# A change to a kernel

A Trainium2 kernel in raw Bass. Each change is traced through the code before it is run; then its result is given, and at the end why.

## The inputs

From the reference program:

~~~python
D_MODEL = 1024
BATCH = 1
SEQ = 1024
DEPTH = 1
CTX_LEN = 256
GRID_W = 64
D_MIX = D_MODEL
D_GMLP = D_MIX // 2
G_A = 4
GA_DIM = D_GMLP // G_A
CHUNK_A = 2 * GRID_W
D_MLSTM = D_MIX - D_GMLP
H_B = 4
HV = D_MLSTM // H_B
HK = HV // 2
D_QK = H_B * HK
CONV_W = 3
CHUNK_B = 128
N_GATES = 4 * H_B
D_IN = 2 * D_GMLP + 2 * D_QK + 2 * D_MLSTM + N_GATES
D_FF = 4 * D_MODEL
ALPHA = (2 * DEPTH) ** 0.25
BETA = (8 * DEPTH) ** -0.25
LN_EPS = 1e-5
_first_inputs = first_inputs
_narrow_inputs = first_inputs
DEPTH_2 = 2
HEAD_DIM = 64
ROT_DIM = HEAD_DIM // 4
ROPE_THETA = 500000.0
BLOCK = 128
NORM_EPS = 1e-6
RWKV_HEADS = 6
RWKV_WIDTH = RWKV_HEADS * HEAD_DIM
DECAY_RANK = 64
ICL_RANK = 64
GN_EPS = 64e-5
DECAY_SCALE = math.exp(-0.5)
DSA_HEADS = 4
DSA_WIDTH = DSA_HEADS * HEAD_DIM
IDX_HEADS = 8
IDX_DIM = 32
IDX_ROT_DIM = IDX_DIM // 4
DSA_TOPK = 256
DIL_WINDOWS = (128, 512, 2048)
DIL_RATES = (1, 4, 16)
DIL_GROUPS = 3
DIL_HEADS_PER_GROUP = 2
PLE_DIM = 256
def setup_inputs(seed=0):
    out = dict(first_inputs(seed))
    for name, value in second_inputs(seed + 1).items():
        if name != "x":
            out[name + "_2"] = value
    return out
def setup_inputs(seed=0):
    import zlib
    import numpy as np
    out = dict(_drawn_inputs(seed))
    spreads = {}
    factors = {'norm_g_2': 8.0,
     'rwkv_w_up_2': 200.0,
     'rwkv_a0_2': 8.0,
     'rwkv_a_up_2': 4.734,
     'rwkv_k_k_2': 200.0,
     'rwkv_k_a_2': 8.0,
     'rwkv_r_k_2': 5.496,
     'rwkv_ln_g_2': 200.0,
     'rwkv_ln_b_2': 200.0,
     'ple_norm_g_2': 200.0,
     'p_2': 57.995,
     'rwkv_w0_2': 39.774,
     'ple_w_gate_2': 64.0,
     'ple_w_proj_2': 58.278}
    for name, (base, spread) in spreads.items():
        noise = np.random.default_rng([zlib.crc32(name.encode()), seed]).standard_normal(out[name].shape)
        drawn = base * np.exp(spread * noise) if base else spread * noise
        out[name] = __import__('jax').numpy.asarray(drawn.astype(out[name].dtype))
    for name, factor in factors.items():
        out[name] = (out[name] * factor).astype(out[name].dtype)
    return out
~~~

## The kernel

This version passes the check below. Parts that the changes do not touch are left out, as marked.

~~~python
from collections import Counter
from contextlib import ExitStack
import math
import numpy as np
from itertools import chain, islice
import concourse.bass as bass
from concourse import mybir
F32 = mybir.dt.float32
U8 = mybir.dt.uint8
BF16 = mybir.dt.bfloat16
ALU = mybir.AluOpType
ACT = mybir.ActivationFunctionType
# ... lines 13 to 18 left out
NT = SEQ // P
# ... lines 20 to 24 left out
G_A, GA = 4, 128
# ... lines 26 to 33 left out
START = 0
# ... lines 35 to 101 left out
def front(nc, A, hT, hC, W):
    NA, NCH, G = NT + NTC, 4, 4
# ... lines 104 to 272 left out
def mlstm_in(nc, A, S, hT, hC, WO):
# ... lines 274 to 278 left out
    CHUNKS = ZIN_CHUNKS
# ... lines 280 to 288 left out
    with Phase(nc, "zin") as ph:
# ... lines 290 to 305 left out
        names = ("const_in made evicted padded convd qk_ready gated expd logd lf_ready cum_made cum_ready step diag_a kr_turned kr_ready arow "
                 "diag_g ea_ready ea_exp grow scores gmask wexp weighted kw_ready num_made own_made num_out own_out zeroed z2_zero vstep "
                 "ada_made part_out ada_summed row_out")
        (const_in, made, evicted, padded, convd, qk_ready, gated, expd, logd, lf_ready, cum_made, cum_ready, step, diag_a, kr_turned, kr_ready,
# ... lines 310 to 324 left out
        with ph.block() as block:
            @block.sync
            def _(sp):
# ... lines 328 to 352 left out
                for r, (c, n) in enumerate(ROUNDS):
                    if r in FIRST[1:5]:
                        sp.wait_ge(made, START + r)
# ... lines 356 to 387 left out
            def _(pe):
                hs = lambda n, k: hC[:, k, n * P:(n + 1) * P] if n < NTC else hT[:, k, (n - NTC) * P:(n - NTC + 1) * P]
                def round_(r):
# ... lines 391 to 404 left out
                    mm.then_inc(made, 1)
# ... lines 406 to 423 left out
                def first(j):
                    n = TILES[j]
                    if j == 0:
                        pe.wait_ge(qk_ready, START + 2)
# ... lines 428 to 440 left out
                def second(j):
# ... lines 442 to 448 left out
                    pe.wait_ge(qk_ready, START + 4)
# ... lines 450 to 490 left out
            def _(act):
                def take(r):
# ... lines 493 to 496 left out
                    act.wait_ge(made, START + r + 1)
# ... lines 498 to 509 left out
                def silu(q):
# ... lines 511 to 517 left out
                    ins.then_inc(qk_ready, 1)
# ... lines 519 to 694 left out
    row = lambda q: S["mod"][0, q * D:(q + 1) * D]
# ... lines 696 to 829 left out
def mid(nc, A, S, ph, W, M, hT, Z):
    row = lambda q: S["mod"][0, q * D:(q + 1) * D]
    NG = G_A
# ... lines 833 to 860 left out
    with ph.block() as block:
# ... lines 862 to 1087 left out
        def _(pe):
            def mix(n):
# ... lines 1090 to 1092 left out
                for q in range(NG):
# ... lines 1094 to 1134 left out
    row = lambda q: S["mod"][0, q * D:(q + 1) * D]
# ... lines 1136 to 1150 left out
        sums = ph.sb("sums", [P, 2, 3, COL])
# ... lines 1152 to 1160 left out
        bk = ph.ps("bk", [P, 8, COL])
# ... lines 1162 to 1660 left out
HD = 64
# ... lines 1662 to 1665 left out
RWH = RW // HD
# ... lines 1667 to 1671 left out
DSA_H = 4
# ... lines 1673 to 1679 left out
    row = lambda n: rows_to_all(A[f"rwkv_{n}_2"][l])
    V, at = {}, 0
# ... lines 1682 to 1694 left out
    V, at = {}, 0
# ... lines 1696 to 1795 left out
def rwkv(nc, A, S, l, hT, Z, L, W, ph):
    NG = 3
    LV = 5
    with ph:
# ... lines 1800 to 1807 left out
        xT = ph.sb("xT", [P, NG, 4, P])
        mT = ph.sb("mT", [P, 2, RWH, 4, HD])
        Tb = ph.sb("Tb", [P, 2, NG, 2, 2, HD])
        PS = ph.sb("PS", [P, RWH, HD])
# ... lines 1812 to 1814 left out
        bk = ph.ps("bk", [P, 8, 512])
# ... lines 1816 to 1826 left out
        K = NG * LV
        pairs = lambda ap: ap.rearrange("p (m t) -> p m t", t=P)
        half = lambda c: (slice(64 * c, 64 * c + 64), slice(64 * (1 - c), 64 * (1 - c) + 64))
        col = lambda h: slice(h * HD, (h + 1) * HD)
        part = lambda m, q: zc[:, m % 4, q * RW:(q + 1) * RW]
        blocks = lambda ap: ap.rearrange("p (m t) -> p m t", t=HD)
        both = (slice(0, 64), slice(64, 128))
        T_of = lambda n, h, pr: Tb[pr, n % 2, h // 2, 0, h % 2, :]
        TT_of = lambda n, h, pr: Tb[pr, n % 2, h // 2, 1, h % 2, :]
        with ph.block() as block:
# ... lines 1837 to 1860 left out
            def _(gp):
# ... lines 1862 to 1877 left out
                gp.wait_ge(t_made, START + K * NT)
# ... lines 1879 to 1885 left out
            def _(dve):
# ... lines 1887 to 1928 left out
                def scaled(m):
                    b = m % 2
                    dve.wait_ge(f_ready, START + m + 1)
                    dve.wait_ge(turned, START + NG * m)
# ... lines 1933 to 1940 left out
                def mask(n, h):
# ... lines 1942 to 1944 left out
                    dve.tensor_tensor(mT[:, n % 2, h, :, :], blocks(bk[:, (3, 0, 1, 2, 3, 0)[h], 0:4 * HD]), masks[:, :, :], ALU.mult).then_inc(masked, 1)
                def first_pairs(n, g):
                    L = mT[:, n % 2, 2 * g:2 * g + 2, 0, :]
# ... lines 1948 to 1950 left out
                def take_P(n, k):
                    q, g = divmod(k, NG)
                    dve.wait_ge(p_made, START + n * K + k + 1)
                    dve.tensor_tensor(PS[:, 2 * g:2 * g + 2, :], blocks(bk[:, k % 2, 0:2 * HD]), bc_mid(levels[:, q, :], 2),
# ... lines 1955 to 1973 left out
                for n in range(NT + 1):
# ... lines 1975 to 1986 left out
                    if n == NT:
                        dve.wait_ge(L["dil_const"], START + 2 * DMA)
                        dve.wait_ge(L["dil_in"][0][0], START + 2 * dil_n_in(0) * DMA)
                        dve.wait_ge(turned, START + NG * NT)
                        dil_rope(dve, Z, rope_step, 0, 0, rope_tmp[0]).then_inc(L["roped"][0], 1)
                    if n <= NT:
                        rest = side(n)
                        if n < NT:
                            for k in range(K):
# ... lines 1996 to 2002 left out
            def _(act):
# ... lines 2004 to 2028 left out
                def turn_in(n, q):
                    act.wait_ge(turned, START + NG * n + q + 1)
# ... lines 2031 to 2054 left out
                def take_first(n, g):
                    act.wait_ge(T_turned, START + NG * n + g + 1)
                    act.activation(Tb[:, n % 2, g, 0, :, :], blocks(bk[:, 1 + g, 0:2 * HD]), ACT.Copy).then_inc(t_out, 1)
                def take_T(n, k):
                    g = k % NG
                    act.wait_ge(t_made, START + n * K + k + 1)
                    if k < K - NG:
# ... lines 2062 to 2071 left out
                        yield from take_S(n - 1, 0)
                        yield
                        yield
                        yield from take_S(n - 1, 1)
                        yield from take_y(n - 1)
                for n in range(NT + 1):
                    if n + 1 < NT:
                        low(n + 1)
                    if n < NT:
                        for q in range(NG):
                            turn_in(n, q)
                    if 1 <= n <= NT:
                        take_dv(n - 1)
                    if n + 1 < NT:
                        tanhs(n + 1)
                    if 1 <= n <= NT:
                        take_uw(n - 1)
                    if n + 1 < NT:
                        sums(n + 1)
                    if n <= NT:
                        rest = side(n)
                        if n < NT:
                            for g in range(NG):
                                take_first(n, g)
                            for k in range(K):
                                take_T(n, k)
                                if k >= 3:
                                    next(rest, None)
                        for _ in rest:
                            pass
            @block.tensor
            def _(pe):
                def turn_low(m):
                    pe.wait_ge(in_[m % 4], START + (m // 4 + 1) * 2 * DMA)
                    if m >= 1:
                        pe.wait_ge(cums_out, START + m)
                    if m >= 3:
                        pe.wait_ge(y_read, START + m - 2)
                    pe.transpose(bk[:, 7, 0:P], zc[:, m % 4, 4 * RW:4 * RW + P], ident[:, :]).then_inc(wd_turned, 1)
                def low(m):
                    pe.wait_ge(wdT_ready, START + m + 1)
                    if m >= 3:
                        pe.wait_ge(S_ready, START + 2 * (m - 2))
                    for q in range(2):
                        pr = slice(64 * q, 64 * q + 64)
                        mm = pe.matmul(bk[:, 5 + q, 0:RW], wdT[pr, :], ups[pr, :], start=True, stop=True)
                    mm.then_inc(lowrank, 1)
                def sums(m):
                    pe.wait_ge(sig, START + m + 1)
                    pe.matmul(bk[:, 7, 0:RW], tri[:, :], la[:, 0, :], start=True, stop=True)
                    pe.matmul(bk[:, 4, 0:RW], blk[:, :], la[:, 0, :], start=True, stop=True).then_inc(cums, 1)
                def turns(n):
                    pe.wait_ge(x4_ready, START + n + 1)
                    pe.wait_ge(t_out, START + (K + NG) * n)
                    for q in range(NG):
                        for m in range(4):
                            mm = pe.transpose(bk[:, q, m * P:(m + 1) * P], x4[:, m, q * P:(q + 1) * P], ident[:, :])
                        mm.then_inc(turned, 1)
                def score(n, g):
                    banks = ((3, 0), (1, 2), (3, 0))[g]
                    if g < 2:
                        pe.wait_ge(xT_ready, START + NG * n + (1, 3)[g])
                    else:
                        pe.wait_ge(masked, START + RWH * n + 2)
                    for q in range(2):
                        for po in both:
                            for pr, bank in zip(both, banks):
                                mm = pe.matmul(bk[po, bank, q * P:(q + 1) * P], xT[pr, g, 2 + q, po], xT[pr, g, 0:2, po], start=True, stop=True)
                                if q and po is both[1]:
                                    mm.then_inc(scores, 1)
                def turn_first(n, g):
                    pe.wait_ge(TT_first, START + NG * n + g + 1)
                    pe.wait_ge(masked, START + RWH * n + 3 + g)
                    for h in range(2):
                        for pr in both:
                            mm = pe.matmul(bk[pr, 1 + g, col(h)], Tb[pr, n % 2, g, 1, h, :], id64[pr, :], start=True, stop=True)
                    mm.then_inc(T_turned, 1)
                def make_P(n, k):
                    g = k % NG
                    pe.wait_ge(t_out, START + (K + NG) * n + k + 1)
                    if k == 0:
                        pe.wait_ge(masked, START + RWH * (n + 1))
                    for h in range(2):
                        for pr in both:
                            mm = pe.matmul(bk[pr, k % 2, col(h)], mT[pr, n % 2, 2 * g + h, 0, :], T_of(n, 2 * g + h, pr), start=True, stop=True)
                    mm.then_inc(p_made, 1)
                def make_T(n, k):
                    g = k % NG
                    pe.wait_ge(p_out, START + n * K + k + 1)
                    if k >= 2:
                        pe.wait_ge(t_out, START + (K + NG) * n + NG + k - 1)
                    for h in range(2):
                        if k < K - NG:
                            for pr in both:
                                pe.matmul(bk[pr, 2 + k % 2, col(h)], TT_of(n, 2 * g + h, pr), PS[pr, 2 * g + h, :], start=True, stop=True)
                        for pr in both:
                            mm = pe.matmul(bk[pr, 2 + k % 2, col(2 + h)], PS[pr, 2 * g + h, :], TT_of(n, 2 * g + h, pr), start=True, stop=True)
                    mm.then_inc(t_made, 1)
                def values(n):
                    v = heads(part(n, 2))
                    if n >= 1:
                        pe.wait_ge(r2_ready, START + n)
                    for h in range(RWH):
                        for pr in both:
                            mm = pe.matmul(bk[pr, 4, col(h)], mT[pr, n % 2, h, 2, :], v[pr, h, :], start=True, stop=True)
                    mm.then_inc(dv_made, 1)
                def solved(n):
                    pe.wait_ge(dv_ready, START + n + 1)
                    pe.wait_ge(t_out, START + (K + NG) * (n + 1))
                    if n + 2 < NT:
                        pe.wait_ge(pre, START + n + 3)
                    else:
                        pe.wait_ge(S_ready, START + 2 * n)
                    for h in range(RWH):
                        for pr in both:
                            mm = pe.matmul(bk[pr, 5 + h // 3, (h % 3) * P:(h % 3 + 1) * P], TT_of(n, h, pr), wv[pr, n % 3, h, :], start=True, stop=True)
                    mm.then_inc(uw_made, 1)
                def outputs(n):
                    v = heads(part(n, 2))
                    pe.wait_ge(uw_ready, START + n + 1)
                    if n + 2 < NT:
                        pe.wait_ge(cums_out, START + n + 3)
                    else:
                        pe.wait_ge(y_read, START + n)
                    for h in range(RWH):
                        for pr in both:
                            pe.matmul(bk[pr, 7, col(h)], mT[pr, n % 2, h, 1, :], uw[pr, h, 0:HD], start=h == 0, stop=False, skip_group_check=True)
                        for pr in both:
                            pe.matmul(bk[pr, 7, col(h)], mT[pr, n % 2, h, 3, :], v[pr, h, :], start=False, stop=False, skip_group_check=True)
                def chunks(n, hs):
                    v = heads(part(n, 2))
                    for h in hs:
                        at = col(h)
                        for pr, po in (half(0), half(1)):
                            pe.matmul(bk[pr, 4, at], uw[pr, h, HD:P], mT[pr, n % 2, h, 1, :], start=True, stop=False)
                            pe.matmul(bk[po, 6, at], be[pr, n % 3, at], uw[pr, h, 0:HD], start=h == 0, stop=False, skip_group_check=True)
                        for pr, po in (half(0), half(1)):
                            pe.matmul(bk[pr, 4, at], rf[pr, n % 3, at], ident[pr, pr], start=False, stop=True)
                            pe.matmul(bk[po, 6, at], ke[pr, n % 3, at], v[pr, h, :], start=False, stop=False, skip_group_check=True)
                        for pr, po in (half(0), half(1)):
                            mm = pe.matmul(bk[pr, 5, at], uw[pr, h, HD:P], be[pr, n % 3, at], start=True, stop=True)
                    if hs[-1] == RWH - 1:
                        mm.then_inc(last_made, 1)
                def carry(n, c):
                    pr, po = half(c)
                    if c == 0:
                        pe.wait_ge(r2_ready, START + n + 1)
                        pe.wait_ge(tr_ready, START + n + 1)
                    if n or c:
                        pe.wait_ge(S_ready, START + 2 * n + c)
                    for h in range(RWH):
                        pe.matmul(bk[pr, 7, col(h)], r2[pr, col(h)], St[pr, col(h)], start=False, stop=h == RWH - 1, skip_group_check=True)
                        mm = pe.matmul(bk[po, 6, col(h)], tr[pr, col(h)], St[pr, col(h)], start=False, stop=h == RWH - 1, skip_group_check=True)
                    mm.then_inc(S_made, 1)
                def tail(n):
                    outputs(n)
                    yield
                    for hs in ((0, 1), (2, 3), (4, 5)):
                        chunks(n, hs)
                        yield
                    yield
                    yield
                    yield
                    carry(n, 0)
                    yield
                    yield
                    yield
                    carry(n, 1)
                    yield
                pe.wait_ge(first_in, START + N_FIRST * DMA)
                pe.wait_ge(zeroed, START + 1)
                for n in range(NT + 1):
                    ahead, behind = n + 1 < NT, n >= 1
                    if ahead:
                        turn_low(n + 1)
                    if n < NT:
                        turns(n)
                    if ahead:
                        low(n + 1)
                    if behind:
# ... lines 2252 to 2262 left out
                    if n < NT:
                        for g in range(NG):
                            turn_first(n, g)
                        make_P(n, 0)
                        for k in range(K):
                            if k + 1 < K:
# ... lines 2269 to 2320 left out
def dsa_attend(nc, A, S, l_, hT, Z, L_, B, sc, rph):
    NM = NT * DSA_H
    R = rwkv_constants(A, l_, L_["early"])
    with Phase(nc, "datt") as ph:
# ... lines 2325 to 2330 left out
        nm, l = ph.sb("nm", [P, NM]), ph.sb("l", [P, NM])
# ... lines 2332 to 2336 left out
        ones_set, step, gstep, made, masked, expd, turned, pT_ready, o_made, inv_ready, o_read, row_done, chosen, mask_ready = (
            ph.sem(n) for n in ("ones_set step gstep made masked expd turned pT_ready o_made inv_ready o_read row_done chosen "
# ... lines 2339 to 2342 left out
        for m in range(NM):
# ... lines 2344 to 2348 left out
        with ph.block() as block:
# ... lines 2350 to 2363 left out
            def _(pe):
# ... lines 2365 to 2367 left out
                def scores(m):
# ... lines 2369 to 2376 left out
                    mm.then_inc(made, 1)
# ... lines 2378 to 2405 left out
                for m in range(NM):
                    if m + 2 < NM:
# ... lines 2408 to 2442 left out
            def _(dve):
# ... lines 2444 to 2465 left out
                def attend(m):
# ... lines 2467 to 2469 left out
                    dve.wait_ge(made, START + m + 1)
# ... lines 2471 to 2490 left out
                for m in range(NM):
# ... lines 2492 to 2503 left out
            def _(act):
# ... lines 2505 to 2516 left out
                for m in range(NM):
                    if m + 1 < NM:
# ... lines 2519 to 2530 left out
    v = rows.rearrange("(j n m) c -> m j n c", n=NT, m=2)
    return [(slice(64 * m, 64 * m + 64), slice(0, NT), v[m]) for m in range(2)]
def dil_buffers(Z):
    room = Z["room"]
    return carve(room, 0, [3 * NT, 6, HD]).rearrange("p (g n) h c -> p g n h c", g=3), carve(room, 9216, [3, 2 * P]), carve(room, 9984, [3 * NT, 2, 8])
def dil_constants(sp, A, Z, L):
    z, masks, cs = dil_buffers(Z)
    sp.dma_start(cs[:, :, :, :], A["rope_dil"]).then_inc(L["dil_const"], DMA)
    sp.dma_start(masks[:, :, :], A["dil_masks"]).then_inc(L["dil_const"], DMA)
def dil_rows(sp, S, Z, L, gi):
    z = dil_buffers(Z)[0]
    for q in range(3):
        c = DIL0 + 384 * q + P * gi
        for pr, ns, src in dil_views(S["z2"][1:SEQ + 1, :][:, c:c + P], gi):
            sp.dma_start(z[pr, gi, ns, 2 * q:2 * q + 2, :].rearrange("p n h c -> p n (h c)"), src).then_inc(L["dil_in"][gi][q // 2], DMA)
def dil_n_in(gi):
    return 1 if RATES[gi] == 1 else 2
def dil_rope(eng, Z, sem, done, gi, tm):
    z, masks, cs = dil_buffers(Z)
    x = z[:, gi, :, 0:4, :]
    x1, x2 = x[:, :, :, 0:8], x[:, :, :, 8:16]
    cos, sin = (cs[:, gi * NT:(gi + 1) * NT, q, :].unsqueeze(2).to_broadcast([P, NT, 4, 8]) for q in range(2))
    eng.tensor_tensor(tm[:, 0], x1, cos, ALU.mult)
    eng.tensor_tensor(tm[:, 1], x2, sin, ALU.mult)
    eng.tensor_tensor(tm[:, 2], x2, cos, ALU.mult)
    eng.tensor_tensor(tm[:, 3], x1, sin, ALU.mult).then_inc(sem, 1)
    eng.wait_ge(sem, START + done + 1)
    eng.tensor_tensor(x1, tm[:, 0], tm[:, 1], ALU.subtract)
    return eng.tensor_tensor(x2, tm[:, 2], tm[:, 3], ALU.add)
def dilated(nc, A, S, l, Z, L, W):
    NG = 3
    with Phase(nc, "dil") as ph:
        z, masks, cs = dil_buffers(Z)
        ident = L["ident"]
        qk = carve(L["spare"], 0, [2, 2, NT, P])
        att = carve(L["early"], 0, [4, 2, 2 * P])
        pT = carve(L["spare"], 4096, [2, 4, P])
        o = carve(L["spare"], 5120, [NG, NT, P + 4])
        pa = ph.ps("pa", [P, 2, 2, 512])
        pq = ph.ps("pq", [P, 2, 2, P])
        pt = ph.ps("pt", [P, 2, 4, P])
        po = ph.ps("po", [P, 512])
        turned_qk, qk_ready = (ph.sem(n) for n in "turned_qk qk_ready".split())
        roped = L["roped"]
        made, masked, expd, turned_p, pT_ready, o_made, o_out, stored = (
            ph.sem(n) for n in "made masked expd turned_p pT_ready o_made o_out stored".split())
        const_in, in_ = L["dil_const"], L["dil_in"]
        NM = NG * NT
        has_prev = lambda m: (m // NT == 0 and m > 0) or (m // NT == 1 and m % 2 == 1)
        wide = lambda m: 2 * P if has_prev(m) else P
        n_in = lambda gi: len(dil_views(S["y2"], gi))
        y3 = S["y3"].rearrange("t b c -> t (b c)")
        with ph.block() as block:
            @block.sync
            def _(sp):
                for k, (dst, src) in enumerate(((W["out"], A["w_out_2"][l]), (W["gate"], A["ple_w_gate_2"][l]))):
                    for c in (0, COL):
                        sp.dma_start(dst[:, :, c:c + COL], src[:, c:c + COL].rearrange("(k p) n -> p k n", p=P)).then_inc(W["loaded"][k], DMA)
                n_stores = 0
                for gi in range(NG):
                    sp.wait_ge(o_out, START + (gi + 1) * NT)
                    for pr, ns, dst in dil_views(y3[:, gi * (P + 4):(gi + 1) * (P + 4)], gi):
                        sp.dma_start(dst, o[pr, gi, ns, :]).then_inc(stored, DMA)
                        n_stores += 1
                sp.wait_ge(stored, START + n_stores * DMA)
            @block.vector
            def _(dve):
                def take_scores(m):
                    mk = masks[:, 0, :] if has_prev(m) else masks[:, 2 if m // NT == 2 else 1, P:]
                    a, w = m % 4, wide(m)
                    dve.wait_ge(made, START + m + 1)
                    if m >= 4:
                        dve.wait_ge(turned_p, START + m - 3)
                    gi, n = divmod(m, NT)
                    for h in range(2):
                        ins = dve.tensor_tensor_reduce(att[:, a, h, 0:w], pa[:, m % 2, h, 0:w], mk, -float(HD) ** -0.5, BIG, ALU.add, ALU.min,
                                                       o[:, gi, n, P + h:P + h + 1])
                    ins.then_inc(masked, 1)
                def take_o(m):
                    gi, n = divmod(m, NT)
                    dve.wait_ge(o_made, START + m + 1)
                    dve.wait_ge(expd, START + m + 1)
                    dve.tensor_copy(o[:, gi, n, 0:P], po[:, 0:P]).then_inc(o_out, 1)
                dve.wait_ge(const_in, START + 2 * DMA)
                for j in range(4):
                    dve.wait_ge(L["y1_stored"][j], START + NT // 4 * DMA)
                for m in range(-2, NM):
                    if m + 2 < NM:
                        take_scores(m + 2)
                    if m >= 1:
                        take_o(m - 1)
                take_o(NM - 1)
            @block.scalar
            def _(act):
                def take_qk(j):
                    gi, n = divmod(2 * j, NT)
                    act.wait_ge(turned_qk, START + j + 1)
                    if gi == 2:
                        act.wait_ge(made, START + NT)
                    act.activation(qk[:, gi % 2, :, n:n + 2, :], pq[:, :, :, :].rearrange("p n q t -> p q n t"), ACT.Copy).then_inc(qk_ready, 1)
                def exps(m):
                    gi, n = divmod(m, NT)
                    w = wide(m)
                    act.wait_ge(masked, START + m + 1)
                    for h in range(2):
                        ins = act.activation(att[:, m % 4, h, 0:w], att[:, m % 4, h, 0:w], ACT.Exp, scale=-1.0, bias=o[:, gi, n, P + h:P + h + 1],
                                             accum_out=o[:, gi, n, P + 2 + h:P + 3 + h])
                    ins.then_inc(expd, 1)
                def take_pT(m):
                    k = wide(m) // P
                    act.wait_ge(turned_p, START + m + 1)
                    if m >= 2:
                        act.wait_ge(o_made, START + m - 1)
                    act.activation(pT[:, m % 2, 0:2 * k, :], pt[:, m % 2, 0:2 * k, :], ACT.Copy).then_inc(pT_ready, 1)
                take_qk(0)
                take_qk(1)
                for m in range(-1, NM):
                    if m + 1 < NM:
                        exps(m + 1)
                    if m >= 0:
                        take_pT(m)
                    if m >= 0 and m % 2 == 0 and m // 2 + 2 < NM // 2:
                        take_qk(m // 2 + 2)
            @block.tensor
            def _(pe):
                def turn_qk(j):
                    gi, n = divmod(2 * j, NT)
                    pe.wait_ge(roped[gi], START + 1)
                    if j >= 1:
                        pe.wait_ge(qk_ready, START + j)
                    for i in range(2):
                        for q in range(2):
                            mm = pe.transpose(pq[:, i, q, :], z[:, gi, n + i, 2 * q:2 * q + 2, :].rearrange("p h c -> p (h c)"), ident[:, :])
                    mm.then_inc(turned_qk, 1)
                def scores(m):
                    gi, n = divmod(m, NT)
                    pe.wait_ge(qk_ready, START + m // 2 + 1)
                    if m >= 2:
                        pe.wait_ge(masked, START + m - 1)
                    first = n - 1 if has_prev(m) else n
                    for h in range(2):
                        pr = slice(64 * h, 64 * h + 64)
                        mm = pe.matmul(pa[:, m % 2, h, 0:wide(m)], qk[pr, gi % 2, 0, n, :],
                                       qk[pr, gi % 2, 1, first:n + 1, :].rearrange("p n t -> p (n t)"), start=True, stop=True)
                    mm.then_inc(made, 1)
                def turn_p(m):
                    k = wide(m) // P
                    pe.wait_ge(expd, START + m + 1)
                    if m >= 2:
                        pe.wait_ge(pT_ready, START + m - 1)
                    for h in range(2):
                        for b in range(k):
                            mm = pe.transpose(pt[:, m % 2, k * h + b, :], att[:, m % 4, h, b * P:(b + 1) * P], ident[:, :])
                    mm.then_inc(turned_p, 1)
                def values(m):
                    gi, n = divmod(m, NT)
                    k = wide(m) // P
                    pe.wait_ge(in_[gi][1], START + n_in(gi) * DMA)
                    pe.wait_ge(pT_ready, START + m + 1)
                    if m >= 1:
                        pe.wait_ge(o_out, START + m)
                    for h in range(2):
                        for b in range(k):
                            mm = pe.matmul(po[:, h * HD:(h + 1) * HD], pT[:, m % 2, k * h + b, :], z[:, gi, n + 1 - k + b, 4 + h, :],
                                           start=b == 0, stop=b == k - 1)
                    mm.then_inc(o_made, 1)
                pe.wait_ge(const_in, START + 2 * DMA)
                turn_qk(0)
                scores(0)
                turn_qk(1)
                scores(1)
                for m in range(NM):
                    if m % 2 == 0 and m // 2 + 2 < NM // 2:
                        turn_qk(m // 2 + 2)
                    if m + 2 < NM:
                        scores(m + 2)
                    turn_p(m)
                    if m >= 1:
                        values(m - 1)
                values(NM - 1)
def tail(nc, A, S, l, ph, W, hT, Z, L, out):
    last = out is not None
    ident = L["ident"]
    g, ln = carve(L["early"], 0, [2, D]), carve(L["early"], 2 * D, [2, RW])
    y1, vg, yc = carve(L["spare"], 0, [2, RW + RWH]), carve(L["spare"], 780, [2, 2, RW]), carve(L["spare"], 2316, [2, RW])
    m6, v6 = ph.sb("m6", [P, RWH]), ph.sb("v6", [P, 2, RWH])
    yd = carve(L["spare"], 3084, [NT, 3, P + 4])
    ml = yd[:, :, :, P:P + 4]
    mn, ew, sm = ph.sb("mn", [P, NT, 2]), ph.sb("ew", [P, NT, 3, 2]), ph.sb("sm", [P, NT, 2])
    le = ph.sb("le", [P, NT, 3, 2])
    yr, gd = carve(L["spare"], 6252, [2, D]), ph.sb("gd", [P, 2, RW])
    room = Z["room"]
    yT, xT = (carve(room, q * 2 * D, [2, KC, P]) for q in range(2))
    x = carve(room, 4 * D, [4, D])
    sg, xa = room[:, 8 * D:9 * D], room[:, 9 * D:10 * D]
    xb = carve(L["spare"], 8300, [D])
    junk = ph.sb("junk", [P, D], BF16)
    ss = ph.sb("ss", [P, 2, NT])
    tr, wo, wg, wp = (ph.ps(n, [P, 2, COL]) for n in ("tr", "wo", "wg", "wp"))
    ln_in, g_in, ml_in = (ph.sem(n) for n in ("ln_in", "g_in", "ml_in"))
    y_in, x_in = [ph.sem("y_in0"), ph.sem("y_in1")], [ph.sem(f"x_in{k}") for k in range(4)]
    stored = [ph.sem(f"stored{k}") for k in range(4)]
    names = "mstep exped mix_ready scaled_y merged turned taken_a taken_v proj_made projected wo_made x1_half x1_ready sq1 var1 sd1 rs1 xa_ready".split()
    mstep, exped, mix_ready, scaled_y, merged, turned, taken_a, taken_v, proj_made, projected, wo_made, x1_half, x1_ready, sq1, var1, sd1, rs1, xa_ready = (
        ph.sem(n) for n in names)
    names = "wg_made sigmoid gated x2_ready sq2 var2 sd2 rs2 xb_ready".split()
# ... lines 2737 to 3051 left out
def win2(nc, A, S, l, hT, Z, L, B, sc):
    CHUNKS = WIN_CHUNKS
# ... lines 3054 to 3058 left out
    G, LOW, R, K = (next(i for i, c in enumerate(CHUNKS) if c[0] == n) for n in ("g", "low", "r", "k"))
# ... lines 3060 to 3062 left out
    with Phase(nc, "win2") as ph:
# ... lines 3064 to 3075 left out
        (const_in, mu_in, made, evicted, roped, turned, placed, scored, relu, summed, ranged, rstep, zp_in, gstep, dstep, g_shifted, d_shifted, shaped, n6_ready,
         root, kk_ready) = (ph.sem(n) for n in ("const_in mu_in made evicted roped turned placed scored relu summed ranged rstep zp_in gstep dstep "
# ... lines 3078 to 3091 left out
        with ph.block() as block:
            @block.sync
            def _(sp):
                def load(i):
                    if i >= 2:
                        sp.wait_ge(made, START + (i - 1) * NT)
# ... lines 3098 to 3141 left out
            def _(pe):
                def half(i, t, q0):
# ... lines 3144 to 3151 left out
                    if q0 > 0:
                        mm.then_inc(made, 1)
# ... lines 3154 to 3190 left out
            def _(act):
                def evict(i, t):
# ... lines 3193 to 3195 left out
                    act.wait_ge(made, START + u + 1)
# ... lines 3197 to 3254 left out
            def _(dve):
# ... lines 3256 to 3302 left out
                shift(dve, K, dstep, ON_POOL, d_shifted)
                dve.wait_ge(d_shifted, START + 1)
                dve.tensor_tensor(kk[:, :, :], ot[:, slot(K), :, 0:RW], bc_mid(k_k[:, :], NT), ALU.mult).then_inc(dstep, 1)
# ... lines 3306 to 3346 left out
    same = s // CH == t // CH
# ... lines 3348 to 3367 left out
    orders = []
# ... lines 3369 to 3407 left out
~~~

## The check

Each version is built for the chip and then run in the instruction-level simulator with its race detector on. The run must end, and the outputs must be finite and agree with the reference within bounds. A version can fail by a data race, a semaphore race, a deadlock, NaN or inf, wrong values, a read of memory that it has not written, or a refusal by the build. The simulator fills memory that was never written with NaN and refuses most reads of bytes that still belong to an earlier tile.

## Change 1, to the kernel above

~~~diff
--- before.py
+++ after.py
@@ -2152,20 +2152,25 @@
                     if k == 0:
                         pe.wait_ge(masked, START + RWH * (n + 1))
                     for h in range(2):
-                        for pr in both:
-                            mm = pe.matmul(bk[pr, k % 2, col(h)], mT[pr, n % 2, 2 * g + h, 0, :], T_of(n, 2 * g + h, pr), start=True, stop=True)
+                        for pr, away in ((both[0], both[1]), (both[1], both[0])):
+                            out = away if h and k >= NG else pr
+                            mm = pe.matmul(bk[out, k % 2, col(h)], mT[pr, n % 2, 2 * g + h, 0, :], T_of(n, 2 * g + h, pr), start=True, stop=True)
                     mm.then_inc(p_made, 1)
                 def make_T(n, k):
                     g = k % NG
                     pe.wait_ge(p_out, START + n * K + k + 1)
                     if k >= 2:
                         pe.wait_ge(t_out, START + (K + NG) * n + NG + k - 1)
+                    if k < K - NG:
+                        for h in range(2):
+                            for pr, away in ((both[0], both[1]), (both[1], both[0])):
+                                at = away if h and k >= NG else pr
+                                pe.matmul(bk[pr, 2 + k % 2, col(h)], TT_of(n, 2 * g + h, at), PS[at, 2 * g + h, :], start=True, stop=True)
                     for h in range(2):
-                        if k < K - NG:
-                            for pr in both:
-                                pe.matmul(bk[pr, 2 + k % 2, col(h)], TT_of(n, 2 * g + h, pr), PS[pr, 2 * g + h, :], start=True, stop=True)
-                        for pr in both:
-                            mm = pe.matmul(bk[pr, 2 + k % 2, col(2 + h)], PS[pr, 2 * g + h, :], TT_of(n, 2 * g + h, pr), start=True, stop=True)
+                        for pr, away in ((both[0], both[1]), (both[1], both[0])):
+                            at = away if h and k >= NG else pr
+                            out = away if h and k < K - NG else pr
+                            mm = pe.matmul(bk[out, 2 + k % 2, col(2 + h)], PS[at, 2 * g + h, :], TT_of(n, 2 * g + h, at), start=True, stop=True)
                     mm.then_inc(t_made, 1)
                 def values(n):
                     v = heads(part(n, 2))
~~~

### Trace

1. Hunks, in order.
- make_P: for `h and k >= NG` the output half becomes `away`. It touches bank `k % 2`, columns `col(1)`. Operands and `p_made` stay.
- make_T, first product: moved into its own loop ahead of the second, operands taken at `at`. Bank `2 + k % 2`, columns `col(h)`.
- make_T, second product: operands at `at`, output half `away` for `h and k < K - NG`. Same bank, columns `col(2 + h)`. The `t_made` increment stays last.

Constants: NG=3, LV=5, K=15, K-NG=12. `both` is A=0:64 and B=64:128.

2. Does each half still multiply matching data for h=1? The h=0 case has no swap.
- k=0..2: P_A goes to A. T_A is `matmul(bk[A...], TT_of(A), PS[A])`, at A. TT_A is made from A operands and written to B. After take_T, T[A]=T_A and TT[B]=TT_A.
- k=3..11, middle trip k=7 (g=1): make_P reads mT[A] and T[A], writes B, so PS[B]=P_A. make_T with pr=A has at=B: TT[B]=TT_A and PS[B]=P_A, so T_A lands in A and TT_A in B. The layout holds.
- k=12..14: P_A lands in B, no T product, TT reads B and writes `out = pr` = A. `solved` reads `TT_of(n, h, pr)`, so TT_A is back in place.

The algebra closes, provided the level mask has the same rows in both halves. The lines that fill `levels` are left out.

3. Is any word unwritten when the evictors read it? take_P reads `bk[:, k % 2, 0:2 * HD]`. Make_P writes A and B for both h: 4 blocks, all 128 partitions. make_T for k<12 writes four columns blocks times two halves, 8 matmuls. For k>=12 it writes `col(2)` and `col(3)` on both halves, as before. The footprint is unchanged, so nothing new is unwritten.

4. Do the counts move? `mm.then_inc(p_made, 1)` remains one per k, on the last of four matmuls. `t_made` is one per k, on the second product's last matmul, and matmuls complete in program order by the Trainium skill's TensorE page. gp's `t_made, START + K * NT` is still met. DVE and ACT wait for `n * K + k + 1` on the respective counters. Semaphores close.

5. Are old readers finished before a bank is reused? make_T(k) for k>=2 waits `t_out` at `NG + k - 1` within the block, which is take_T(k-2), the previous reader of bank `2 + k % 2`. make_T(k) waits `p_out` for take_P(k) before reading PS. Both evictors handle both halves, so swapping halves does not bypass either wait. The exact make_P/make_T interleaving has lines left out, but the diff does not change it.

6. Are operands legal? lhsT and rhs both start at `pr` in make_P and both at `at` in make_T, 64 rows each. Outputs start at partition 0 or 64, with 64 columns. Row tile from the operands and column tile from the output give (0,64) or (64,0), which the passing `chunks` also forms through `bk[po, 6, at]`. Each product has `start=True, stop=True` and is complete in one matmul, so cleared written bits lose no partial sum.

7. May matmuls from different row tiles now meet in one bank and quadrant? Run make_P(n,3), bank 1:
- h=0: rows A to A; rows B to B.
- h=1: rows A to B; rows B to A.

The second writes partitions 64:128 of bank 1 from row tile 64. The third writes partitions 64:128 of bank 1 from row tile 0. Columns are 0:64 and 64:128, but both are in the same 2 KiB bank. No wait stands between them; all four follow the one `t_out` wait. Before the change, rows A always wrote A and rows B wrote B, hence disjoint quadrants.

The Trainium skill's PSUM page says different row tiles cannot access one bank at the same time and software must synchronize them; two such writes of one tiling mode into one bank × quadrant raise the collision, measured at four or more columns. Here there are 64. Program-order start and completion does not close this: the TensorE page has matmuls on separate tiles overlapping.

8. Does make_T meet it earlier? At k=0, bank 2: the T products are A→A, B→B, A→A, B→B. The second product's h=0 gives A→A, B→B, then h=1 gives A→B and B→A. Again B→B is followed directly by A→B in bank 2, no wait between. So the first meeting is already make_T(0,0). At k=3, T has B→B, B→A, A→B, with A→B after B→B in bank 3 and no wait. For k=12, TT h=0 is A→A, B→B, then h=1 has at=B, out=A: rows B to A close behind rows A to A in bank 2.

9. Could a different bank separate them, as elsewhere? `score` uses `for pr, bank in zip(both, banks)`, so each row half has its own bank. `low` uses `5 + q`. In `chunks` bank 6 takes rows A only to B and rows B only to A, and bank 4 takes pr to pr. Those keep one row tile per bank and quadrant within the burst. The changed lines use one bank index, `2 + k % 2` or `k % 2`, for all mappings; nothing separates them.

10. Weighing: values, counts and footprints come out right on the printed lines. The fault is the unsynchronized pair of PE writes from row tiles 0 and 64 into one bank and quadrant, first in make_T(0,0), then make_P(0,3) and every later round. The forecast is a PSUM bank conflict. The doubt that remains is whether the detector flags two matmuls on the same queue.

Verdict before the run: it fails with a data race (chance of passing: 24 in 100).

### Result

The version failed with a data race.

~~~text
PsumBankConflict: PSUM bank conflict (core 0): PE WRITE(rwkv_bk) and the earlier PE WRITE(rwkv_bk) both use PSUM bank 2, partitions 64-95, and nothing orders them: the earlier instruction is PE instruction #3982 and engine PE is only synchronized with PE instructions through #3972. PSUM collision: two Tensor Engine matmuls from different row tiles (stationary operands at SBUF partitions 64 and 0, tiling mode 64x64) write the same PSUM bank quadrant (partitions 64-127 and 64-127) without ordering. The PE array runs different row tiles of one tiling mode concurrently; on trn2 this is NRT error 1004 (PSUM_COLLISION) at 4 or more fp32 columns per matmul and silently wrong sums at 1-2 columns.
Prior Instruction I-13404 :  PE Matmult out=[dt.float32@rwkv_bk_set+263296:[[4096, 64], [1, 64]]] in=[dt.float32@rwkv_Tb_set+98432:[[1536, 64], [1, 64]], dt.float32@rwkv_PS_set+24576:[[384, 64], [1, 64]]] start_tensor_calc=True stop_tensor_calc=True tile_size=(64, 64) tile_position=(64, 64) 
Current Instruction I-13405 :  PE Matmult out=[dt.float32@rwkv_bk_set+263360:[[4096, 64], [1, 64]]] in=[dt.float32@rwkv_Tb_set+192:[[1536, 64], [1, 64]], dt.float32@rwkv_PS_set+64:[[384, 64], [1, 64]]] start_tensor_calc=True stop_tensor_calc=True tile_size=(64, 64) tile_position=(0, 64) 
~~~

## Trying a fix

Step 8 found this in `make_T(0, 0)`: I-13404 writes bank 2, partitions 64-127 from row tile 64; I-13405 writes there from row tile 0, synchronized only through #3972. A repair needs a completion wait at every change between straight and crossed halves, also in `make_P`.

~~~diff
--- before.py
+++ after.py
@@ -1826,4 +1826,5 @@
         rope_tmp = [v.rearrange("p a c -> p (a c)")[:, 0:4 * NT * 4 * 8].rearrange("p (q n h c) -> p q n h c", q=4, n=NT, h=4) for v in (x4, f)]
         K = NG * LV
+        halves_done = ph.sem("halves_done")
         pairs = lambda ap: ap.rearrange("p (m t) -> p m t", t=P)
         half = lambda c: (slice(64 * c, 64 * c + 64), slice(64 * (1 - c), 64 * (1 - c) + 64))
@@ -2147,4 +2148,9 @@
                             mm = pe.matmul(bk[pr, 1 + g, col(h)], Tb[pr, n % 2, g, 1, h, :], id64[pr, :], start=True, stop=True)
                     mm.then_inc(T_turned, 1)
+                n_settled = [0]
+                def settle(mm):
+                    n_settled[0] += 1
+                    mm.then_inc(halves_done, 1)
+                    pe.wait_ge(halves_done, START + n_settled[0])
                 def make_P(n, k):
                     g = k % NG
@@ -2153,4 +2159,6 @@
                         pe.wait_ge(masked, START + RWH * (n + 1))
                     for h in range(2):
+                        if h and k >= NG:
+                            settle(mm)
                         for pr, away in ((both[0], both[1]), (both[1], both[0])):
                             out = away if h and k >= NG else pr
@@ -2164,8 +2172,12 @@
                     if k < K - NG:
                         for h in range(2):
+                            if h and k >= NG:
+                                settle(mm)
                             for pr, away in ((both[0], both[1]), (both[1], both[0])):
                                 at = away if h and k >= NG else pr
-                                pe.matmul(bk[pr, 2 + k % 2, col(h)], TT_of(n, 2 * g + h, at), PS[at, 2 * g + h, :], start=True, stop=True)
+                                mm = pe.matmul(bk[pr, 2 + k % 2, col(h)], TT_of(n, 2 * g + h, at), PS[at, 2 * g + h, :], start=True, stop=True)
                     for h in range(2):
+                        if h != (NG <= k < K - NG):
+                            settle(mm)
                         for pr, away in ((both[0], both[1]), (both[1], both[0])):
                             at = away if h and k >= NG else pr
~~~

Each change of mapping inside one bank now follows a wait on the last matmul of the preceding mapping. There are 36 such waits for each of 8 tiles, 288 in each call of `rwkv`, each increment ordered after the previous wait. Waits between rounds already order reuse of the bank. The risks are one more semaphore, likely within the allocation, and the left-out `levels` rows and `take_T` lines, which must treat both halves alike. Chance of passing: 84 in 100.

The patched version passed the check.

The run confirms that the added waits order the writes and that values and counts close with the swapped halves; it was not made on a chip. The patch cures the fault and keeps the whole swap. It gives up the overlap of the h=0 and h=1 products wherever the mapping changes. For k=3..11 `make_T` waits twice; issuing the second product first would need one wait. A wait at every change of mapping is not the only repair: a separate bank for each row tile, as in `score`, would also meet the rule, though no run tried it here. No run tested the hunks in `make_P` and `make_T` apart.

## Why change 1 failed

The rule stands in the Trainium skill's PSUM page: matmuls from different row tiles of one tiling mode may not write one bank and quadrant unordered, and neither disjoint columns nor queue order separates them. Before the change, operands and output of each of these products lay in the same half, so each row tile kept to its own quadrants. A chip would be harmed: at 64 fp32 columns the page gives error 1004.

The trace in hindsight. Step 8 decided it, with the rule from step 7, and named the first meeting.

Step 10's list, "first in make_T(0,0), then make_P(0,3)", leaves out `make_T(0, 1)` and `make_T(0, 2)`, which carry the same pair in banks 3 and 2.

The first result settles step 10's doubt: the detector does flag two matmuls on the same queue. Step 2's algebra rested on the left-out filling of `levels`, and step 5 on the left-out interleaving. The patched version keeps the same swaps and passes, which bears out both. The failing run stopped at its first collision, so the later ones, `make_P(0, 3)` among them, follow from the code and were not reported.

To carry over. When a change moves a matmul's operands or its output to other partitions, list the row tile (operand start) and column tile (output start) of each neighbouring matmul per PSUM bank. Two row tiles of one tiling mode must not write one bank and quadrant without a wait or an explicit drain between them, even at disjoint columns on the same queue.
